# A change to a kernel

A Trainium2 kernel in raw Bass. Each change is traced through the code before it is run; then its result is given, and at the end why.

## The inputs

From the reference program:

~~~python
D_MODEL = 1024
BATCH = 1
SEQ = 256
DEPTH = 2
N_MIXERS = 2
CONV_WIDTH = 3
MLA_HEADS = 8
Q_LORA = 384
KV_LORA = 256
QK_NOPE = 128
QK_ROPE = 64
QK_HEAD = QK_NOPE + QK_ROPE
V_HEAD = 128
ROPE_THETA = 10000.0
ATTN_BLOCK = 128
PEER_HEADS = 8
PEER_KEYS = 128
PEER_EXPERTS = PEER_KEYS * PEER_KEYS
PEER_DKEY = 256
PEER_HALF = PEER_DKEY // 2
PEER_TOPK = 16
PEER_CHUNK = 128
NORM_EPS = 1e-6
kernel_name = "hybrid_shortconv_mla_peer_adaln"
_drawn_inputs = setup_inputs
def setup_inputs(seed: int = 0) -> dict:
    key = jax.random.key(seed)
    ks = jax.random.split(key, 24)
    f32 = jnp.float32
    n_conv = (DEPTH + N_MIXERS - 1) // N_MIXERS
    n_mla = DEPTH // N_MIXERS
    D = D_MODEL
    def nrm(k, shape, std):
        return jax.random.normal(k, shape, f32) * std
    def gain(k, shape):
        return 1.0 + 0.02 * jax.random.normal(k, shape, f32)
    x = jax.random.normal(ks[0], (BATCH, SEQ, D), f32)
    c = jax.random.normal(ks[1], (BATCH, D), f32)
    positions = jnp.broadcast_to(jnp.arange(SEQ, dtype=jnp.int32)[None, :], (BATCH, SEQ))
    return {
        "x": x,
        "c": c,
        "positions": positions,
        "tok_norm": gain(ks[2], (DEPTH, D)),
        "ch_norm": gain(ks[3], (DEPTH, D)),
        "ada_w": nrm(ks[4], (DEPTH, D, 6 * D), 0.5 * D ** -0.5),
        "ada_b": nrm(ks[5], (DEPTH, 6 * D), 0.02),
        "conv_in_w": nrm(ks[6], (n_conv, D, 3 * D), D ** -0.5),
        "conv_w": nrm(ks[7], (n_conv, CONV_WIDTH, D), CONV_WIDTH ** -0.5),
        "conv_out_w": nrm(ks[8], (n_conv, D, D), D ** -0.5),
        "mla_in_w": nrm(ks[9], (n_mla, D, Q_LORA + KV_LORA + QK_ROPE), D ** -0.5),
        "q_a_norm": gain(ks[10], (n_mla, Q_LORA)),
        "kv_a_norm": gain(ks[11], (n_mla, KV_LORA)),
        "q_b_w": nrm(ks[12], (n_mla, Q_LORA, MLA_HEADS * QK_HEAD), Q_LORA ** -0.5),
        "kv_b_w": nrm(ks[13], (n_mla, KV_LORA, MLA_HEADS * (QK_NOPE + V_HEAD)), KV_LORA ** -0.5),
        "q_norm": gain(ks[14], (n_mla, QK_HEAD)),
        "k_norm": gain(ks[15], (n_mla, QK_HEAD)),
        "mla_out_w": nrm(ks[16], (n_mla, MLA_HEADS * V_HEAD, D), (MLA_HEADS * V_HEAD) ** -0.5),
        "peer_q_w": nrm(ks[17], (DEPTH, D, PEER_HEADS * PEER_DKEY), D ** -0.5),
        "peer_subkeys": nrm(ks[18], (DEPTH, PEER_HEADS, 2, PEER_KEYS, PEER_HALF), PEER_HALF ** -0.5),
        "peer_u": nrm(ks[19], (DEPTH, PEER_EXPERTS, D), D ** -0.5),
        "peer_v": nrm(ks[20], (DEPTH, PEER_EXPERTS, D), 0.5),
    }
def setup_inputs(seed=0):
    import zlib
    import numpy as np
    out = dict(_drawn_inputs(seed))
    spreads = {}
    factors = {'tok_norm': 3.017,
     'ch_norm': 19.67,
     'q_a_norm': 8.0,
     'kv_a_norm': 8.0,
     'q_norm': 8.0,
     'k_norm': 8.0}
    for name, (base, spread) in spreads.items():
        noise = np.random.default_rng([zlib.crc32(name.encode()), seed]).standard_normal(out[name].shape)
        drawn = base * np.exp(spread * noise) if base else spread * noise
        out[name] = __import__('jax').numpy.asarray(drawn.astype(out[name].dtype))
    for name, factor in factors.items():
        out[name] = (out[name] * factor).astype(out[name].dtype)
    return out
~~~

## The kernel

This version passes the check below. Parts that the changes do not touch are left out, as marked.

~~~python
from contextlib import ExitStack
import numpy as np
import concourse.bass as bass
from concourse import mybir
F32 = mybir.dt.float32
F32R = mybir.dt.float32r
BF16 = mybir.dt.bfloat16
F16 = mybir.dt.float16
U32 = mybir.dt.uint32
I32 = mybir.dt.int32
ALU = mybir.AluOpType
ACT = mybir.ActivationFunctionType
AX = mybir.AxisListType
P = 128
D = 1024
KB = D // P
T = 256
TT = T // P
HEADS = 8
Q_LORA, KV_LORA, ROPE, NOPE, VH = 384, 256, 64, 128, 128
HALF_ROPE = ROPE // 2
QB, KVB = Q_LORA // P, KV_LORA // P
KEYS, TOPK = 128, 16
PAIRS = 2 * HEADS
SEL = HEADS * TOPK
# ... lines 26 to 32 stand in the diff
GROUPS = T // GT
G_SCALE = 2.0 ** 14
NEG = -3.0e38
C_ID, C_ONE, C_MASK, C_ROW, C_IOTA, C_ROWCOL, C_FREQ = 0, 128, 256, 640, 1152, 1168, 1172
C_N = 1176
V_TOK, V_CH, V_ADAB, V_CONV, V_QA, V_KVA, V_QN, V_KN = 0, 16, 32, 128, 152, 155, 157, 160
V_N = 164
STAGES = [("conv_in", 24), ("conv_out", 8), ("sel0", 32), ("ahead0", 16), ("mix0", 192), ("last0", 32),
# ... lines 41 to 43 left out
for _name, _count in [("conv_in", 24), ("conv_out", 8), ("peer_q0", 16), ("mla_in", 7), ("q_b", 6), ("k_b", 4),
# ... lines 45 to 56 left out
def program(nc, xT_in, c_in, pos_in, vec_in, con_in, ada_in, pan_in, key_in, iota_in, u_in, v_in, out):
    ctx = ExitStack()
    with ctx:
        def sb(name, shape, dt=F32):
            return ctx.enter_context(nc.sbuf_tensor(name, shape, dt))
        def sem(name):
            return ctx.enter_context(nc.semaphore(name))
        xT = sb("xT", [P, KB * T])
        con = sb("con", [P, C_N])
        vec = sb("vec", [P, V_N])
# ... lines 67 to 80 stand in the diff
        ia_t = sb("ia_t", [P, T], BF16)
        ib_t = sb("ib_t", [P, T], BF16)
        g32_t = sb("g32_t", [P, T])
        gh_t = sb("gh_t", [P, T], F16)
        gl_t = sb("gl_t", [P, T], F16)
        hot_b = sb("hot_b", [P, 2, KEYS * GT], BF16)
        hot_a = sb("hot_a", [P, 2, QUART * GT], BF16)
        hot_gh = sb("hot_gh", [P, 2, QUART * GT], F16)
        hot_gl = sb("hot_gl", [P, 2, QUART * GT], F16)
        w32 = sb("w32", [P, 2 * T])
        wt_hi = sb("wt_hi", [P, 2, 2 * T], F32R)
        wt_lo = sb("wt_lo", [P, 2, 2 * T], F32R)
        zero = sb("zero", [P, P], F32R)
# ... lines 94 to 101 left out
        top_i = ring_g[:, 5632:6144].bitcast(U32).rearrange("p (t n) -> p t n", t=TT)
        best_v = ring_g[:, 6144:6400].rearrange("p (t n) -> p t n", t=TT)
        best_p = ring_g[:, 6400:6656].bitcast(U32).rearrange("p (t n) -> p t n", t=TT)
        gate = ring_g[:, 6656:6912].rearrange("p (t n) -> p t n", t=TT)
        topi = ring_g[:, 6912:6976].bitcast(U32)
        bestp = ring_g[:, 6976:7008].bitcast(U32)
        dec_u = ring_g[:, 7040:7296].bitcast(U32).rearrange("p (x n) -> p x n", x=2)
# ... lines 109 to 114 stand in the diff
        conv_t = arena[:, 3072:3072 + T]
        qn = arena[:, 0:2048]
        qr = arena[:, 2048:3072]
        kn = arena[:, 3072:5120]
        kr = arena[:, 5120:6144]
        vv = arena[:, 6144:8192]
        sqn = arena[:, 8192:10240]
        sqr = arena[:, 10240:11264]
        rot = arena[:, 11264:12288]
        qz = arena[:, 12288:16384]
        kraw = act32[:, 0:512]
        lat = act32[:, 512:512 + 5 * T]
        smax = sb("smax", [P, 2, 2])
        ssum = sb("ssum", [P, 2, 2])
        topv = arena[:, 0:TT * 2 * TOPK]
        work = arena[:, 256:256 + TT * P]
        cand = arena[:, 512:512 + TT * 256]
        cwork = arena[:, 1024:1024 + TT * 256]
        bestv = arena[:, 1536:1536 + TT * TOPK]
# ... lines 134 to 140 left out
        ps = [ctx.enter_context(nc.psum_tensor(f"bank{b}", [P, 512], F32)) for b in range(8)]
        PAN = ps[0:2]
        STAT = ps[2]
        SC = ps[3:5]
# ... lines 145 to 156 left out
        hi_done = sem("panel_hi_ready")
        lo_done = sem("panel_lo_ready")
        pan_done = sem("panel_multiplied")
# ... lines 160 to 165 stand in the diff
        sum_ready = sem("square_sums_ready")
        rms_ready = sem("rms_ready")
        f32_ready = sem("activations_f32_ready")
        act_hi_ready = sem("activations_hi_ready")
        act_ready = sem("activations_split")
        sc_done = sem("key_scores_ready")
        sc_used = sem("key_scores_used")
        sc_seen = sem("key_scores_seen")
# ... lines 174 to 177 left out
        hot_ready = sem("one_hots_ready")
# ... lines 179 to 208 left out
        block = ctx.enter_context(nc.Block())
# ... lines 210 to 213 left out
        @block.sync
        def _(sp):
            def load(src, index, stage, j, unroll=0, it=0, width=D):
                slot, _, _, n = ring(stage, j, unroll, it)
                sp.wait_ge(lo_done, n)
                sp.dma_start(raw[:, slot, 0:width], src[bass.ds(index, 1), :, 0:width].rearrange("o p n -> p (o n)")
# ... lines 220 to 229 stand in the diff
                    for p in range(2):
                        load(pan_in, it * 2 + (DENSE[f"peer_q{l}"] + p), f"sel{l}", 2 * p, 4, it)
                        load(u_in, it * 2 + (k0 + p), f"sel{l}", 2 * p + 1, 4, it)
                with sp.Fori(0, 4) as it:
                    for j in range(4):
                        load(u_in, it * 4 + (k0 + 16 + j), f"ahead{l}", j, 4, it)
                for q in range(3):
                    with sp.Fori(0, 8) as it:
                        for e in range(4):
# ... lines 239 to 246 stand in the diff
            sp.dma_start(crow[:], c_in.partition_broadcast(P)).then_inc(s_const, 16)
            sp.dma_start(vec[:], vec_in).then_inc(s_const, 16)
# ... lines 249 to 266 stand in the diff
                load_panel("mla_in", j)
            sp.wait_ge(x_ready, 2)
            sp.dma_start(posi, pos_in.partition_broadcast(P)).then_inc(s_pos, 16)
            for j in range(RAW, 7):
                load_panel("mla_in", j)
            for j in range(6):
                load_panel("q_b", j, width=2 * Q_LORA)
            for j in range(4):
                load_panel("k_b", j, width=2 * KV_LORA)
            for j in range(2):
                load_panel("v_b", j)
            with sp.Fori(0, 2) as it:
                for j in range(4):
                    load_panel("mla_out", j, 4, it)
            sp.wait_ge(act_ready, 6)
            sp.dma_start(keys, key_in[1]).then_inc(s_key, 16)
            load_experts(1)
            sp.wait_ge(x_ready, 4)
            sp.dma_start(out, xT[:]).then_inc(s_out, 16)
            sp.wait_ge(s_out, 16)
        @block.tensor
        def _(pe):
# ... lines 289 to 296 left out
            def wait_panel(stage, j, unroll=0, it=0):
                _, half, _, n = ring(stage, j, unroll, it)
# ... lines 299 to 301 left out
            def full_panel(stage, j, unroll=0, it=0):
                half = wait_panel(stage, j, unroll, it)
                product(PAN[j % 2][:, 0:T], half, 0, KB, 0).then_inc(pan_done, 1)
# ... lines 305 to 309 left out
            def wait_split(stage, j, unroll, it):
                _, half, _, n = ring(stage, j, unroll, it)
                pe.wait_ge(lo_done, n + RAW)
                return half
            def u_panel(l, stage, j, unroll, it, nth, bank):
                half = wait_split(stage, j, unroll, it)
                pe.wait_ge(pan_read[l], nth)
                product(bank[:, 0:T], half, 0, KB, 0).then_inc(pan_done, 1)
            def v_panel(stage, j, unroll, it, par, e):
                half = wait_split(stage, j, unroll, it)
# ... lines 320 to 327 left out
            def scatter(l, par, count):
                pe.wait_ge(hot_ready, count)
                pe.wait_ge(g_read, count)
# ... lines 331 to 337 left out
            def peer(l):
# ... lines 339 to 341 left out
                with pe.Fori(0, 8) as it:
                    for p in range(2):
# ... lines 344 to 346 left out
                        pe.wait_ge(sc_used, it * 2 + (16 * l + p + 1))
# ... lines 348 to 350 left out
                        mm.then_inc(sc_done, 1)
                for t in range(TT):
                    pe.wait_ge(dec_done, TT * l + t + 1)
                    for n, src in enumerate((eab[:, (2 * t) * SEL:(2 * t + 1) * SEL],
                                             eab[:, (2 * t + 1) * SEL:(2 * t + 2) * SEL], gate[:, t, :])):
                        mm = pe.transpose(GB[t][:, n * P:(n + 1) * P], src, ident)
                    mm.then_inc(idx_done, 1)
                with pe.Fori(0, 4) as it:
                    for j in range(4):
                        scatter(l, j % 2, it * 4 + (64 * l + j + 1))
                        u_panel(l, f"ahead{l}", j, 4, it, it * 4 + (33 + j), PAN[j % 2])
                for n in range(4):
                    pe.matmul(YB[n][:], zero[:], act_hi[:, 0:512], start=True, stop=False, skip_group_check=True)
                for q in range(3):
                    with pe.Fori(0, 8) as it:
                        for s in range(2):
                            j = 64 * q + 4 * s
# ... lines 368 to 375 stand in the diff
                        pe.wait_ge(wt_ready, it * 2 + (64 * l + 48 + s + 1))
                        v_panel(f"last{l}", 2 * s, 4, it, s, 0)
                        v_panel(f"last{l}", 2 * s + 1, 4, it, s, 1)
                pe.wait_ge(y_copied, l + 1)
                for t in range(TT):
                    for g in range(2):
                        if 2 * t + g >= 2:
                            pe.wait_ge(yt_added, 4 * l + 2 * t + g - 1)
                        for k in range(4):
                            o = t * D + (4 * g + k) * P
# ... lines 386 to 388 left out
            def attention():
# ... lines 390 to 401 left out
                for j in range(6):
                    half = wait_panel("q_b", j)
                    product(PAN[j % 2][:, 0:T], half, 0, QB, 0)
                    product(PAN[j % 2][:, T:2 * T], half, Q_LORA, QB, 0).then_inc(pan_done, 1)
                for j in range(4):
                    half = wait_panel("k_b", j)
                    product(PAN[j % 2][:, 0:T], half, 0, KVB, QB)
                    product(PAN[j % 2][:, T:2 * T], half, KV_LORA, KVB, QB).then_inc(pan_done, 1)
# ... lines 410 to 419 left out
                for i in range(8):
# ... lines 421 to 423 left out
                    for e in range(2):
# ... lines 425 to 427 left out
                        for x in range(2):
                            row = (h % 4) if i < 4 else 0
# ... lines 430 to 472 left out
            pe.sem_inc(pan_done, 2)
            pe.sem_inc(g_done, 2)
# ... lines 475 to 488 left out
        def _(act):
            def split_hi(stage, j, unroll=0, it=0, width=D):
                slot, half, count, n = ring(stage, j, unroll, it)
                act.wait_ge(landed[slot], count)
                act.wait_ge(pan_done, n)
                nc.scalar.copy(w_hi[:, half, 0:width], raw[:, slot, 0:width]).then_inc(hi_done, 1)
            def split_act(n, src, width):
                act.wait_ge(f32_ready, n)
                nc.scalar.copy(act_hi[:, 0:width], src).then_inc(act_hi_ready, 1)
# ... lines 498 to 504 left out
            def gelu(l, stage, j, unroll, it, bank, slot):
                act.wait_ge(pan_done, ring(stage, j, unroll, it)[3] + 2)
                nc.scalar.activation(ring_g[:, bass.ds(slot * T, T)], bank[:, 0:T], ACT.Gelu).then_inc(pan_read[l], 1)
            def copy_gates(quarter, par, count, token0):
                act.wait_ge(g_done, count + 2)
# ... lines 510 to 512 left out
            def split_weighted(par, count):
                act.wait_ge(w_mul, count)
                nc.scalar.copy(wt_hi[:, par, :], w32[:]).then_inc(wt_hi_ready, 1)
            def peer(l):
                normalise(2 * l + 2)
                split_act([3, 7][l], act32, KB * T)
                act.sem_inc(pan_read[l], 2)
                with act.Fori(0, 8) as it:
                    for p in range(2):
                        split_hi(f"sel{l}", 2 * p + 1, 4, it)
                        act.wait_ge(pan_done, ring(f"sel{l}", 2 * p, 4, it)[3] + 2)
                        nc.scalar.copy(q_sb[:, p, :], PAN[0][:, 0:T]).then_inc(pan_read[l], 1)
                        split_hi(f"sel{l}", 2 * p + 2, 4, it)
                        gelu(l, f"sel{l}", 2 * p + 1, 4, it, PAN[1], it * 2 + p)
                act.wait_ge(gate_in, l + 1)
                nc.scalar.activation(gate, gate, ACT.Exp).then_inc(gate_exp, 1)
                with act.Fori(0, 4) as it:
                    for j in range(4):
# ... lines 531 to 557 stand in the diff
                i.then_inc(y_copied, 1)
            act.sem_inc(g_read, 2)
            act.wait_ge(s_const, 80)
            nc.scalar.activation(crow[:], crow[:], ACT.Silu).then_inc(s_silu, 1)
            split_hi("conv_in", 0)
# ... lines 563 to 565 left out
            with act.Fori(0, 2) as it:
                for j in range(12):
                    split_hi("conv_in", j + 1, 12, it)
            split_act(2, act32, KB * T)
            with act.Fori(0, 2) as it:
# ... lines 571 to 596 left out
            for i in range(8):
# ... lines 598 to 605 left out
                nc.scalar.activation(rms[:], (OV, STAT)[i % 2][:], ACT.Sqrt, bias=eps[:], scale=1.0 / QK_HEAD
                                     ).then_inc(head_rms, 1)
            for i in range(HEADS + 1):
                if i < HEADS:
                    act.wait_ge(s_masked, i + 1)
                    for t, (c0, c1) in enumerate(((0, P), (P, 3 * P))):
                        e = nc.scalar.activation(s_sb[:, i % 2, c0:c1], s_sb[:, i % 2, c0:c1], ACT.Exp,
                                                 bias=smax[:, i % 2, t:t + 1], scale=float(QK_HEAD) ** -0.5,
                                                 accum_out=ssum[:, i % 2, t:t + 1])
                    e.then_inc(p_exp, 1)
                if i >= 1:
                    act.wait_ge(p_tr, i)
                    nc.scalar.copy(pT[:, (i - 1) % 2, :], TR[(i - 1) % 2][:, 0:384]).then_inc(p_copied, 1)
            split_act(6, act32, KB * T)
            with act.Fori(0, 2) as it:
# ... lines 621 to 626 stand in the diff
                slot, half, _, n = ring(stage, j, unroll, it)
                dve.wait_ge(hi_done, n)
                dve.tensor_tensor(w_lo[:, half, 0:width], raw[:, slot, 0:width], w_hi[:, half, 0:width].bitcast(F32),
                                  ALU.subtract).then_inc(lo_done, 1)
            def split_act(n, src, width):
                dve.wait_ge(act_hi_ready, n)
                dve.tensor_tensor(act_lo[:, 0:width], src, act_hi[:, 0:width].bitcast(F32), ALU.subtract
                                  ).then_inc(act_ready, 1)
            def wait_product(stage, j, unroll=0, it=0):
# ... lines 636 to 651 stand in the diff
                                         op0=ALU.add, op1=ALU.mult)
                dve.wait_ge(rms_ready, n)
                dve.reciprocal(rstd[:, 0:T], rms[:, 0:T])
                dve.drain()
                dve.tensor_tensor(act32.rearrange("p (k t) -> p k t", t=T), xT[:].rearrange("p (k t) -> p k t", t=T),
                                  rstd[:, 0:T].unsqueeze(1).broadcast_to([P, KB, T]), ALU.mult)
                dve.drain()
                for k in range(KB):
                    i = dve.tensor_scalar(act32[:, k * T:(k + 1) * T], act32[:, k * T:(k + 1) * T], gain[:, k:k + 1],
                                          mod[:, sh + k:sh + k + 1], ALU.mult, ALU.add)
                i.then_inc(f32_ready, 1)
            def add_to_x(stage, l, last_count):
                dve.sem_inc(evac[stage], 2)
                with dve.Fori(0, 2) as it:
                    for j in range(4):
                        split_lo(stage, j + 1, 4, it)
                        wait_product(stage, j, 4, it)
                        xk = xT[:, bass.ds((it * 4 + j) * T, T)]
                        dve.scalar_tensor_tensor(out=xk, in0=PAN[j % 2][:, 0:T],
                                                 scalar=mod[:, bass.ds(it * 4 + (j + mod_col(l, 2)), 1)], in1=xk,
# ... lines 672 to 678 stand in the diff
                for t in range(TT):
                    dve.max_index(idx[t][:, 0:8], vals[t][:, 0:8], src[t])
                for t in range(TT):
# ... lines 682 to 687 stand in the diff
                dve.drain()
                for t in range(TT):
                    dve.max_index(idx[t][:, 8:16], vals[t][:, 8:16], spare[t])
            def select(l):
# ... lines 692 to 721 stand in the diff
                                  ).then_inc(gate_in, 1)
                for t in tiles:
                    dve.tensor_scalar(dec_u[:, 0, :], best_p[:, t, :], 4, None, ALU.logical_shift_right)
                    dve.tensor_scalar(dec_u[:, 1, :], best_p[:, t, :], 15, None, ALU.bitwise_and)
                    dve.tensor_copy(tif, top_i[:, t, :])
                    dve.drain()
                    dve.tensor_copy(dec_f, dec_u.rearrange("p x n -> p (x n)"))
                    for x in range(2):
                        dve.drain()
                        e4 = eq.rearrange("p (h k j) -> p h k j", h=HEADS, k=TOPK)
                        place = dec_f[:, x * SEL:(x + 1) * SEL].rearrange("p (h k) -> p h k", k=TOPK)
                        dve.tensor_tensor(e4, place.unsqueeze(3).broadcast_to([P, HEADS, TOPK, TOPK]),
                                          con[:, C_IOTA:C_IOTA + TOPK].unsqueeze(1).unsqueeze(1)
                                          .broadcast_to([P, HEADS, TOPK, TOPK]), ALU.is_equal)
                        dve.drain()
                        key = tif.rearrange("p (h x j) -> p h x j", h=HEADS, x=2)[:, :, x, :]
                        dve.tensor_tensor(e4, e4, key.unsqueeze(2).broadcast_to([P, HEADS, TOPK, TOPK]), ALU.mult)
# ... lines 739 to 741 left out
                    if t == 0:
                        dve.wait_ge(gate_exp, l + 1)
                        dve.tensor_reduce(esum, hk(gate), AX.X, ALU.add)
# ... lines 745 to 747 left out
                        dve.tensor_tensor(hk(gate), hk(gate), esum.unsqueeze(2).broadcast_to([P, TT * HEADS, TOPK]),
                                          ALU.mult)
                    dve.drain()
                    dve.sem_inc(dec_done, 1)
                for t in tiles:
                    dve.wait_ge(idx_done, TT * l + t + 1)
                    c = slice(t * P, (t + 1) * P)
                    dve.tensor_copy(ia_t[:, c], GB[t][:, 0:P])
                    dve.tensor_copy(ib_t[:, c], GB[t][:, P:2 * P])
                    dve.tensor_scalar(g32_t[:, c], GB[t][:, 2 * P:3 * P], G_SCALE, None, ALU.mult)
                dve.drain()
                dve.tensor_copy(gh_t[:], g32_t[:])
# ... lines 760 to 776 stand in the diff
                dve.tensor_tensor(w32[:], ring_g[:, bass.ds(slot * T, 2 * T)], arena[:, bass.ds(key * T, 2 * T)],
                                  ALU.mult).then_inc(w_mul, 1)
            def split_weighted(par, count):
                dve.wait_ge(wt_hi_ready, count)
                dve.tensor_tensor(wt_lo[:, par, :], w32[:], wt_hi[:, par, :].bitcast(F32), ALU.subtract
                                  ).then_inc(wt_ready, 1)
# ... lines 783 to 814 stand in the diff
                        for k in range(4):
                            kk = 4 * g + k
                            xk = xT[:, kk * T + t * P:kk * T + (t + 1) * P]
                            c = mod_col(l, 5) + kk
                            i = dve.scalar_tensor_tensor(out=xk, in0=GB[g][:, k * P:(k + 1) * P],
                                                         scalar=mod[:, c:c + 1], in1=xk, op0=ALU.mult, op1=ALU.add)
                        i.then_inc(yt_added, 1)
                dve.drain()
                dve.sem_inc(x_ready, 1)
# ... lines 824 to 828 left out
            def reduced(out_ap, shift):
                dve.tensor_scalar(tmp, ang, 1.0 / TWO_PI, shift / TWO_PI, ALU.mult, ALU.add)
# ... lines 831 to 835 left out
                src = ang
                for part in (PI_1, PI_2, PI_3):
                    dve.scalar_tensor_tensor(out=out_ap, in0=tmp, scalar=-part, in1=src, op0=ALU.mult, op1=ALU.add)
                    dve.drain()
                    src = out_ap
# ... lines 841 to 856 left out
            def attention():
# ... lines 858 to 867 left out
                dve.sem_inc(evac["mla_in"], 2)
# ... lines 869 to 875 left out
                dve.sem_inc(lat_in, 1)
# ... lines 877 to 887 left out
                dve.sem_inc(evac["q_b"], 2)
                for j in range(6):
                    split_lo("q_b", j + 1, width=2 * Q_LORA if j < 5 else 2 * KV_LORA)
                    wait_product("q_b", j)
                    dve.tensor_copy(arena[:, j * 2 * T:(j + 1) * 2 * T], PAN[j % 2][:]).then_inc(evac["q_b"], 1)
                dve.sem_inc(evac["k_b"], 2)
                for j in range(4):
                    split_lo("k_b", j + 1, width=2 * KV_LORA if j < 3 else D)
                    wait_product("k_b", j)
                    dve.tensor_copy(kn[:, j * 2 * T:(j + 1) * 2 * T], PAN[j % 2][:]).then_inc(evac["k_b"], 1)
# ... lines 898 to 904 left out
                for i in range(8):
# ... lines 906 to 908 left out
                    for e in range(2):
# ... lines 910 to 915 left out
                        for x in range(2):
                            c = slice((2 * x + h // 4) * T, (2 * x + h // 4 + 1) * T)
                            src = qr[r, c] if i < 4 else kraw[r, x * T:(x + 1) * T]
# ... lines 919 to 922 left out
                    if i == 3:
                        rotate(qr)
                        for h in range(HEADS):
                            z = qz[:, 2 * h * T:(2 * h + 2) * T].rearrange("p (x t) -> p x t", t=T)
                            src = rot.rearrange("p (x i t) -> p x i t", x=2, t=T)[:, :, h // 4, :]
# ... lines 928 to 931 left out
                dve.sem_inc(qk_ready, 1)
                for i in range(HEADS + 2):
# ... lines 934 to 943 left out
                    if 1 <= i <= HEADS:
# ... lines 945 to 948 left out
                        for t, (c0, c1) in enumerate(((0, P), (P, 3 * P))):
                            n = dve.tensor_scalar(s_sb[:, h % 2, c0:c1], s_sb[:, h % 2, c0:c1],
                                                  ssum[:, h % 2, t:t + 1], None, ALU.mult)
# ... lines 952 to 957 left out
                dve.sem_inc(f32_ready, 1)
                split_act(6, act32, KB * T)
                add_to_x("mla_out", 1, 3)
            dve.memset(eps[:], EPS)
            dve.memset(zero[:].bitcast(F32), 0.0)
# ... lines 963 to 973 stand in the diff
            dve.sem_inc(evac["conv_in"], 2)
            with dve.Fori(0, 2) as it:
                for b in range(4):
                    split_lo("conv_in", 3 * b + 1, 12, it)
                    wait_product("conv_in", 3 * b, 12, it)
                    dve.tensor_copy(c_sb, PAN[3 * b % 2][:, 0:T]).then_inc(evac["conv_in"], 1)
                    split_lo("conv_in", 3 * b + 2, 12, it)
                    dve.drain()
# ... lines 982 to 990 stand in the diff
                        dve.drain()
                        dve.scalar_tensor_tensor(out=conv_t, in0=u_pad[:, i:i + T], scalar=tap(i), in1=conv_t,
                                                 op0=ALU.mult, op1=ALU.add)
                    dve.drain()
# ... lines 995 to 1001 stand in the diff
            peer(0)
            attention()
            peer(1)
def shape_constants():
# ... lines 1006 to 1014 left out
    con[:, C_IOTA:C_IOTA + TOPK] = np.arange(TOPK)
# ... lines 1016 to 1018 left out
def kernel(x, c, positions, tok_norm, ch_norm, ada_w, ada_b, conv_in_w, conv_w, conv_out_w,
# ... lines 1020 to 1028 left out
    def packed(p, per):
        n, _, w = p.shape
# ... lines 1031 to 1039 left out
    conv_in = np.stack([ci[KB:2 * KB], ci[2 * KB:3 * KB], ci[0:KB]], 1).reshape(3 * KB, P, D)
# ... lines 1041 to 1052 left out
    vec = np.concatenate(
        [cols(tok_norm), cols(ch_norm), cols(ada_b), cols(conv_w[0]), cols(q_a_norm), cols(kv_a_norm),
         cols(q_norm[0][0:NOPE])] + ropes(q_norm[0]) + [cols(k_norm[0][0:NOPE])] + ropes(k_norm[0]), 1)
    vec = np.pad(vec, ((0, 0), (0, V_N - vec.shape[1])))
# ... lines 1057 to 1076 left out
~~~

## The check

Each version is built for the chip and then run in the instruction-level simulator with its race detector on. The run must end, and the outputs must be finite and agree with the reference within bounds. A version can fail by a data race, a semaphore race, a deadlock, NaN or inf, wrong values, a read of memory that it has not written, or a refusal by the build. The simulator fills memory that was never written with NaN and refuses most reads of bytes that still belong to an earlier tile.

## Change 1, to the kernel above

~~~diff
--- before.py
+++ after.py
@@ -26,7 +26,7 @@
 EPS = 1e-6
 QK_HEAD = NOPE + ROPE
 RAW = 4
-ADA = 2
+ADA = 8
 QUART = KEYS // 4
 AHEAD = QUART
 GT = 16
@@ -67,14 +67,14 @@
         eps = sb("eps", [P, 1])
         crow = sb("crow", [P, D])
         mod = sb("mod", [P, 96])
-        ada_sum = sb("ada_sum", [P, ADA])
+        ada_sum = sb("ada_sum", [P, 4])
         gain = sb("gain", [P, KB])
         raw = sb("raw", [P, RAW, D])
         w_hi = sb("w_hi", [P, 2, D], F32R)
         w_lo = sb("w_lo", [P, 2, D], F32R)
         act_hi = sb("act_hi", [P, KB * T], F32R)
         act_lo = sb("act_lo", [P, KB * T], F32R)
-        ada = sb("ada", [P, ADA, D])
+        ada1 = sb("ada1", [P, D])
         arena = sb("arena", [P, 2 * QUART * T])
         ring_g = sb("ring_g", [P, AHEAD * T])
         iota_x = sb("iota_x", [P, KEYS * GT], BF16)
@@ -109,6 +109,7 @@
         ang = ring_g[:, 7296:7552]
         tmp = ring_g[:, 7552:7808]
         posi = ring_g[:, 7808:8064].bitcast(I32)
+        ada = arena[:, 8192:8192 + ADA * D].rearrange("p (a d) -> p a d", d=D)
         sq = arena[:, 0:2048]
         c_sb = arena[:, 2048:2048 + T]
         u_pad = arena[:, 2560:2560 + T + 2]
@@ -160,6 +161,9 @@
         evac = {n: sem(f"evacuated_{n}") for n, _ in STAGES}
         ada_landed = [sem(f"ada_landed{i}") for i in range(ADA)]
         ada_used = sem("ada_rows_used")
+        ada1_landed = sem("ada1_landed")
+        ada1_used = sem("ada1_used")
+        ada_seen = sem("ada_slot_seen_free")
         s_silu = sem("silu_c_ready")
         x_ready = sem("x_ready")
         sq_ready = sem("squares_ready")
@@ -220,10 +224,6 @@
                              ).then_inc(landed[slot], 16)
             def load_panel(stage, j, unroll=0, it=0, width=D):
                 load(pan_in, it * unroll + (DENSE[stage] + j), stage, j, unroll, it, width)
-            def load_ada(row, slot):
-                sp.wait_ge(ada_used, row + 1)
-                sp.dma_start(ada[:, slot, :], ada_in[bass.ds(row, 1)].rearrange("o p n -> p (o n)")
-                             ).then_inc(ada_landed[slot], 16)
             def load_experts(l):
                 k0 = KEYS * l
                 with sp.Fori(0, 8) as it:
@@ -239,8 +239,6 @@
                             v = k0 + q * QUART + e
                             load(u_in, it * 4 + (v + AHEAD), f"mix{l}", 64 * q + 2 * e, 8, it)
                             load(v_in, it * 4 + v, f"mix{l}", 64 * q + 2 * e + 1, 8, it)
-                            if l == 0 and e % 2:
-                                load_ada(it * 2 + (48 + 16 * q + e // 2), e // 2)
                 with sp.Fori(0, 8) as it:
                     for j in range(4):
                         load(v_in, it * 4 + (k0 + 3 * QUART + j), f"last{l}", j, 4, it)
@@ -249,18 +247,13 @@
             sp.dma_start(xT[:], xT_in).then_inc(s_const, 16)
             sp.dma_start(con[:], con_in).then_inc(s_const, 16)
             sp.dma_start(iota_x[:], iota_in).then_inc(s_const, 16)
-            with sp.Fori(0, 8) as it:
-                for j in range(ADA):
-                    load_ada(it * 2 + j, j)
             with sp.Fori(0, 2) as it:
-                for b in range(4):
-                    for j in range(3):
-                        load_panel("conv_in", 3 * b + j, 12, it)
-                    for j in range(4):
-                        load_ada(it * 16 + (16 + 4 * b + j), j % 2)
+                for j in range(12):
+                    load_panel("conv_in", j, 12, it)
             with sp.Fori(0, 2) as it:
                 for j in range(4):
                     load_panel("conv_out", j, 4, it)
+            sp.wait_ge(ada_used, 48 + ADA)
             sp.dma_start(keys, key_in[0]).then_inc(s_key, 16)
             load_experts(0)
             for j in range(RAW):
@@ -368,8 +361,8 @@
                             u_panel(l, f"mix{l}", j, 8, it, it * 4 + (49 + 32 * q + 2 * s), PAN[0])
                             pe.wait_ge(wt_ready, it * 2 + (64 * l + 16 * q + s + 1))
                             v_panel(f"mix{l}", j + 1, 8, it, s, 0)
+                            u_panel(l, f"mix{l}", j + 2, 8, it, it * 4 + (50 + 32 * q + 2 * s), PAN[1])
                             scatter(l, s, it * 2 + (64 * l + 16 * (q + 1) + s + 1))
-                            u_panel(l, f"mix{l}", j + 2, 8, it, it * 4 + (50 + 32 * q + 2 * s), PAN[1])
                             v_panel(f"mix{l}", j + 3, 8, it, s, 1)
                 with pe.Fori(0, 8) as it:
                     for s in range(2):
@@ -531,27 +524,29 @@
                         split_hi(f"ahead{l}", j + 1, 4, it)
                         copy_gates(0, j % 2, it * 4 + (64 * l + j + 1), (it * 4 + j) * GT)
                         gelu(l, f"ahead{l}", j, 4, it, PAN[j % 2], it * 4 + (16 + j))
+                split_weighted(0, 64 * l + 1)
                 for q in range(3):
                     with act.Fori(0, 8) as it:
                         for s in range(2):
                             j = 64 * q + 4 * s
                             split_hi(f"mix{l}", j + 1, 8, it)
-                            split_weighted(s, it * 2 + (64 * l + 16 * q + s + 1))
                             gelu(l, f"mix{l}", j, 8, it, PAN[0], it * 4 + 2 * s)
                             split_hi(f"mix{l}", j + 2, 8, it)
                             split_hi(f"mix{l}", j + 3, 8, it)
+                            gelu(l, f"mix{l}", j + 2, 8, it, PAN[1], it * 4 + (2 * s + 1))
                             copy_gates(q + 1, s, it * 2 + (64 * l + 16 * (q + 1) + s + 1), (it * 2 + s) * GT)
-                            gelu(l, f"mix{l}", j + 2, 8, it, PAN[1], it * 4 + (2 * s + 1))
+                            split_weighted(1 - s, it * 2 + (64 * l + 16 * q + s + 2))
                             split_hi(f"mix{l}", j + 4, 8, it)
                 def last_body(it, end):
                     for s in range(2):
                         split_hi(f"last{l}", 2 * s + 1, 4, it)
-                        split_weighted(s, it * 2 + (64 * l + 48 + s + 1))
                         if not (end and s):
+                            split_weighted(1 - s, it * 2 + (64 * l + 48 + s + 2))
+                        if not (end and s and l):
                             split_hi(f"last{l}", 2 * s + 2, 4, it)
                 with act.Fori(0, 7) as it:
                     last_body(it, False)
-                last_body(7, l == 1)
+                last_body(7, True)
                 act.wait_ge(pan_done, ring(f"last{l}", 31)[3] + 2)
                 for n in range(4):
                     i = nc.scalar.copy(yrow[:, n * 512:(n + 1) * 512], YB[n][:])
@@ -621,6 +616,19 @@
                 for j in range(4):
                     split_hi("mla_out", j + 1, 4, it)
             peer(1)
+        @block.gpsimd
+        def _(pool):
+            with pool.Fori(0, 48 // ADA) as it:
+                for j in range(ADA):
+                    pool.wait_ge(ada_used, it * ADA + (j + 1))
+                    pool.sem_inc(ada_seen, 1)
+                    pool.dma_start(ada[:, j, :], ada_in[bass.ds(it * ADA + j, 1)].rearrange("o p n -> p (o n)")
+                                   ).then_inc(ada_landed[j], 16)
+            with pool.Fori(0, 48) as it:
+                pool.wait_ge(ada1_used, it + 1)
+                pool.sem_inc(ada_seen, 1)
+                pool.dma_start(ada1[:], ada_in[bass.ds(it + 48, 1)].rearrange("o p n -> p (o n)")
+                               ).then_inc(ada1_landed, 16)
         @block.vector
         def _(dve):
             def split_lo(stage, j, unroll=0, it=0, width=D):
@@ -636,16 +644,22 @@
                 dve.wait_ge(pan_done, ring(stage, j, unroll, it)[3] + 2)
             def mod_col(l, s):
                 return l * 48 + s * KB
-            def ada_block(m):
-                for j in range(ADA):
-                    dve.wait_ge(ada_landed[j], m * 16 + 16)
-                    dve.tensor_tensor_reduce(out=ada[:, j, :], in0=ada[:, j, :], in1=crow[:], scale=1.0, scalar=0.0,
-                                             op0=ALU.mult, op1=ALU.add, accum_out=ada_sum[:, j:j + 1]
+            def modulation(col, n):
+                dve.drain()
+                dve.tensor_tensor(mod[:, bass.ds(col, n)], ada_sum[:, 0:n], vec[:, bass.ds(col + V_ADAB, n)], ALU.add)
+                dve.drain()
+            def ada_rows(m, half, landings):
+                for j in range(4):
+                    slot = half * 4 + j
+                    dve.wait_ge(ada_landed[slot], landings)
+                    dve.tensor_tensor_reduce(out=ada[:, slot, :], in0=ada[:, slot, :], in1=crow[:], scale=1.0,
+                                             scalar=0.0, op0=ALU.mult, op1=ALU.add, accum_out=ada_sum[:, j:j + 1]
                                              ).then_inc(ada_used, 1)
-                dve.drain()
-                dve.tensor_tensor(mod[:, bass.ds(m * ADA, ADA)], ada_sum[:], vec[:, bass.ds(m * ADA + V_ADAB, ADA)],
-                                  ALU.add)
-                dve.drain()
+                modulation(m * 4, 4)
+            def ada1_row(n, j):
+                dve.wait_ge(ada1_landed, n * 16 + 16)
+                dve.tensor_tensor_reduce(out=ada1[:], in0=ada1[:], in1=crow[:], scale=1.0, scalar=0.0, op0=ALU.mult,
+                                         op1=ALU.add, accum_out=ada_sum[:, j:j + 1]).then_inc(ada1_used, 1)
             def normalise(n, l, g0, s0):
                 sh, sc = mod_col(l, s0), mod_col(l, s0 + 1)
                 dve.scalar_tensor_tensor(out=gain[:], in0=mod[:, sc:sc + KB], scalar=1.0, in1=vec[:, g0:g0 + KB],
@@ -672,7 +686,7 @@
                                                  op0=ALU.mult, op1=ALU.add).then_inc(evac[stage], 1)
                 dve.drain()
                 dve.sem_inc(x_ready, 1)
-            def top16(src, vals, idx, spare, after_read=None):
+            def top16_first(src, vals, idx, spare, after_read=None):
                 for t in range(TT):
                     dve.max(vals[t][:, 0:8], src[t])
                 dve.drain()
@@ -682,6 +696,7 @@
                     r = dve.match_replace(spare[t], vals[t][:, 0:8], src[t], NEG)
                 if after_read is not None:
                     r.then_inc(after_read, 1)
+            def top16_second(vals, idx, spare):
                 dve.drain()
                 for t in range(TT):
                     dve.max(vals[t][:, 8:16], spare[t])
@@ -692,30 +707,56 @@
                 tv = lambda t, p: topv[:, (t * 2 + p) * TOPK:(t * 2 + p + 1) * TOPK]
                 ti = lambda t, p: topi[:, (t * 2 + p) * TOPK:(t * 2 + p + 1) * TOPK]
                 tiles = range(TT)
-                with dve.Fori(0, 8) as it:
-                    for p in range(2):
-                        split_lo(f"sel{l}", 2 * p + 1, 4, it)
-                        split_lo(f"sel{l}", 2 * p + 2, 4, it)
-                        dve.wait_ge(sc_done, it * 2 + (16 * l + p + 1))
-                        dve.sem_inc(sc_seen, 1)
-                        top16([SC[p][:, t * P:(t + 1) * P] for t in tiles], [tv(t, p) for t in tiles],
-                              [ti(t, p) for t in tiles], [work[:, t * P:(t + 1) * P] for t in tiles], sc_used)
+                by_tile = lambda a: a.rearrange("p (t n) -> p t n", t=TT)
+                def half_first(p, count):
+                    dve.wait_ge(sc_done, count)
+                    dve.sem_inc(sc_seen, 1)
+                    dve.drain()
+                    top16_first([SC[p][:, t * P:(t + 1) * P] for t in tiles], [tv(t, p) for t in tiles],
+                                [ti(t, p) for t in tiles], [work[:, t * P:(t + 1) * P] for t in tiles], sc_used)
+                def half_second(p):
+                    top16_second([tv(t, p) for t in tiles], [ti(t, p) for t in tiles],
+                                 [work[:, t * P:(t + 1) * P] for t in tiles])
+                pairs = [cand[:, t * 256:(t + 1) * 256] for t in tiles]
+                pairs_left = [cwork[:, t * 256:(t + 1) * 256] for t in tiles]
+                bv16 = [bestv[:, t * TOPK:(t + 1) * TOPK] for t in tiles]
+                bp16 = [bestp[:, t * TOPK:(t + 1) * TOPK] for t in tiles]
+                def pairs_first():
                     dve.drain()
                     for t in tiles:
-                        dve.tensor_tensor(cand[:, t * 256:(t + 1) * 256].rearrange("p (a b) -> p a b", b=TOPK),
+                        dve.tensor_tensor(pairs[t].rearrange("p (a b) -> p a b", b=TOPK),
                                           tv(t, 0).unsqueeze(2).broadcast_to([P, TOPK, TOPK]),
                                           tv(t, 1).unsqueeze(1).broadcast_to([P, TOPK, TOPK]), ALU.add)
                     dve.drain()
-                    top16([cand[:, t * 256:(t + 1) * 256] for t in tiles],
-                          [bestv[:, t * TOPK:(t + 1) * TOPK] for t in tiles],
-                          [bestp[:, t * TOPK:(t + 1) * TOPK] for t in tiles],
-                          [cwork[:, t * 256:(t + 1) * 256] for t in tiles])
-                    dve.drain()
-                    by_tile = lambda a: a.rearrange("p (t n) -> p t n", t=TT)
-                    dve.tensor_copy(top_i[:, :, bass.ds(it * (2 * TOPK), 2 * TOPK)], by_tile(topi))
-                    dve.tensor_copy(best_v[:, :, bass.ds(it * TOPK, TOPK)], by_tile(bestv))
-                    dve.tensor_copy(best_p[:, :, bass.ds(it * TOPK, TOPK)], by_tile(bestp))
-                    dve.drain()
+                    top16_first(pairs, bv16, bp16, pairs_left)
+                def pairs_second(head):
+                    top16_second(bv16, bp16, pairs_left)
+                    dve.drain()
+                    dve.tensor_copy(top_i[:, :, bass.ds(head * (2 * TOPK), 2 * TOPK)], by_tile(topi))
+                    dve.tensor_copy(best_v[:, :, bass.ds(head * TOPK, TOPK)], by_tile(bestv))
+                    dve.tensor_copy(best_p[:, :, bass.ds(head * TOPK, TOPK)], by_tile(bestp))
+                    dve.drain()
+                def head_step(it, first):
+                    split_lo(f"sel{l}", 1, 4, it)
+                    if not first:
+                        half_first(1, it * 2 + 16 * l)
+                        half_second(1)
+                    split_lo(f"sel{l}", 2, 4, it)
+                    if not first:
+                        pairs_first()
+                    split_lo(f"sel{l}", 3, 4, it)
+                    if not first:
+                        pairs_second(it - 1)
+                    half_first(0, it * 2 + (16 * l + 1))
+                    split_lo(f"sel{l}", 4, 4, it)
+                    half_second(0)
+                head_step(0, True)
+                with dve.Fori(1, 8) as it:
+                    head_step(it, False)
+                half_first(1, 16 * l + 16)
+                half_second(1)
+                pairs_first()
+                pairs_second(HEADS - 1)
                 hk = lambda a: a.rearrange("p t (h k) -> p (t h) k", k=TOPK)
                 bv = hk(best_v)
                 dve.tensor_tensor(hk(gate), bv, bv[:, :, 0:1].broadcast_to([P, TT * HEADS, TOPK]), ALU.subtract
@@ -760,17 +801,19 @@
                 dve.drain()
                 dve.tensor_tensor(gl_t[:], g32_t[:], gh_t[:], ALU.subtract)
                 dve.drain()
-            def one_hots(quarter, par, count, token0):
+            each = lambda a, n, token0: a[:, bass.ds(token0, GT)].unsqueeze(1).broadcast_to([P, n, GT])
+            wide = lambda a: a.rearrange("p (b t) -> p b t", t=GT)
+            def second_key_hots(par, count, token0):
                 dve.wait_ge(g_done, count)
-                each = lambda a, n: a[:, bass.ds(token0, GT)].unsqueeze(1).broadcast_to([P, n, GT])
-                wide = lambda a: a.rearrange("p (b t) -> p b t", t=GT)
-                dve.tensor_tensor(wide(hot_b[:, par, :]), each(ib_t, KEYS), wide(iota_x[:]), ALU.is_equal)
-                dve.tensor_tensor(wide(hot_a[:, par, :]), each(ia_t, QUART),
+                dve.tensor_tensor(wide(hot_b[:, par, :]), each(ib_t, KEYS, token0), wide(iota_x[:]), ALU.is_equal)
+            def first_key_hots(quarter, par, token0):
+                dve.tensor_tensor(wide(hot_a[:, par, :]), each(ia_t, QUART, token0),
                                   wide(iota_x[:, quarter * QUART * GT:(quarter + 1) * QUART * GT]), ALU.is_equal)
                 dve.drain()
-                dve.tensor_tensor(wide(hot_gh[:, par, :]), wide(hot_a[:, par, :]), each(gh_t, QUART), ALU.mult)
-                dve.tensor_tensor(wide(hot_gl[:, par, :]), wide(hot_a[:, par, :]), each(gl_t, QUART), ALU.mult
-                                  ).then_inc(hot_ready, 1)
+                for part, g in ((hot_gh, gh_t), (hot_gl, gl_t)):
+                    i = dve.tensor_tensor(wide(part[:, par, :]), wide(hot_a[:, par, :]), each(g, QUART, token0),
+                                          ALU.mult)
+                i.then_inc(hot_ready, 1)
             def weigh(slot, key, count):
                 dve.drain()
                 dve.wait_ge(g_read, count)
@@ -783,32 +826,46 @@
             def experts(l):
                 with dve.Fori(0, 4) as it:
                     for j in range(4):
-                        one_hots(0, j % 2, it * 4 + (64 * l + j + 1), (it * 4 + j) * GT)
+                        second_key_hots(j % 2, it * 4 + (64 * l + j + 1), (it * 4 + j) * GT)
+                        first_key_hots(0, j % 2, (it * 4 + j) * GT)
                         split_lo(f"ahead{l}", j + 1, 4, it)
+                weigh(0, 0, 64 * l + 16 + 2)
+                split_weighted(0, 64 * l + 1)
+                def mix_body(q, it, end):
+                    for s in range(2):
+                        j = 64 * q + 4 * s
+                        token0 = (it * 2 + s) * GT
+                        split_lo(f"mix{l}", j + 1, 8, it)
+                        second_key_hots(s, it * 2 + (64 * l + 16 * (q + 1) + s + 1), token0)
+                        split_lo(f"mix{l}", j + 2, 8, it)
+                        first_key_hots(q + 1, s, token0)
+                        split_lo(f"mix{l}", j + 3, 8, it)
+                        if l == 0:
+                            ada1_row(it * 2 + (16 * q + s), s)
+                        if end and s:
+                            weigh(0, (q + 1) % 2 * QUART, 64 * l + 16 * (q + 2) + 2)
+                        else:
+                            weigh(it * 4 + (2 * s + 2), it * 4 + (q % 2 * QUART + 2 * s + 2), 64 * l + 16 * (q + 1) + 2)
+                        split_lo(f"mix{l}", j + 4, 8, it)
+                        split_weighted(1 - s, it * 2 + (64 * l + 16 * q + s + 2))
+                    if l == 0:
+                        modulation(it * 2 + (48 + 16 * q), 2)
                 for q in range(3):
-                    with dve.Fori(0, 8) as it:
-                        for s in range(2):
-                            j = 64 * q + 4 * s
-                            key = it * 4 + (q % 2 * QUART + 2 * s)
-                            weigh(it * 4 + 2 * s, key, 64 * l + 16 * (q + 1) + 2)
-                            split_lo(f"mix{l}", j + 1, 8, it)
-                            split_weighted(s, it * 2 + (64 * l + 16 * q + s + 1))
-                            one_hots(q + 1, s, it * 2 + (64 * l + 16 * (q + 1) + s + 1), (it * 2 + s) * GT)
-                            split_lo(f"mix{l}", j + 2, 8, it)
-                            split_lo(f"mix{l}", j + 3, 8, it)
-                            split_lo(f"mix{l}", j + 4, 8, it)
-                        if l == 0:
-                            ada_block(it + (24 + 8 * q))
+                    with dve.Fori(0, 7) as it:
+                        mix_body(q, it, False)
+                    mix_body(q, 7, True)
                 def last_body(it, end):
                     for s in range(2):
-                        weigh(it * 4 + 2 * s, it * 4 + (QUART + 2 * s), 64 * l + 64 + 2)
                         split_lo(f"last{l}", 2 * s + 1, 4, it)
-                        split_weighted(s, it * 2 + (64 * l + 48 + s + 1))
                         if not (end and s):
+                            weigh(it * 4 + (2 * s + 2), it * 4 + (QUART + 2 * s + 2), 64 * l + 64 + 2)
+                        if not (end and s and l):
                             split_lo(f"last{l}", 2 * s + 2, 4, it)
+                        if not (end and s):
+                            split_weighted(1 - s, it * 2 + (64 * l + 48 + s + 2))
                 with dve.Fori(0, 7) as it:
                     last_body(it, False)
-                last_body(7, l == 1)
+                last_body(7, True)
                 for t in range(TT):
                     for g in range(2):
                         dve.wait_ge(yt_done, 4 * l + 2 * t + g + 1)
@@ -963,11 +1020,13 @@
             dve.memset(u_pad[:, 0:2], 0.0).then_inc(s_eps, 1)
             dve.sem_inc(lo_done, RAW)
             dve.sem_inc(ada_used, ADA)
+            dve.sem_inc(ada1_used, 1)
             dve.sem_inc(sc_used, 2)
             dve.wait_ge(s_const, 80)
             dve.wait_ge(s_silu, 1)
-            with dve.Fori(0, 8) as it:
-                ada_block(it)
+            with dve.Fori(0, 2) as it:
+                for half in range(2):
+                    ada_rows(it * 2 + half, half, it * 16 + 16)
             normalise(1, 0, V_TOK, 0)
             split_act(1, act32, KB * T)
             split_lo("conv_in", 0)
@@ -982,9 +1041,9 @@
                     wait_product("conv_in", 3 * b + 1, 12, it)
                     dve.tensor_tensor(u_pad[:, 2:2 + T], PAN[(3 * b + 1) % 2][:, 0:T], c_sb, ALU.mult
                                       ).then_inc(evac["conv_in"], 1)
-                    ada_block(it * 8 + (8 + 2 * b))
                     split_lo("conv_in", 3 * b + 3, 12, it)
                     dve.drain()
+                    ada_rows(it * 4 + (4 + b), b % 2, it * 32 + (16 * (b // 2) + 48))
                     tap = lambda i: vec[:, bass.ds(it * 4 + (V_CONV + i * KB + b), 1)]
                     dve.tensor_scalar(conv_t, u_pad[:, 0:T], tap(0), None, ALU.mult)
                     for i in (1, 2):
@@ -995,7 +1054,7 @@
                     wait_product("conv_in", 3 * b + 2, 12, it)
                     dve.tensor_tensor(act32[:, bass.ds((it * 4 + b) * T, T)], PAN[(3 * b + 2) % 2][:, 0:T], conv_t,
                                       ALU.mult).then_inc(evac["conv_in"], 1)
-                    ada_block(it * 8 + (9 + 2 * b))
+            dve.drain()
             dve.sem_inc(f32_ready, 1)
             split_act(2, act32, KB * T)
             add_to_x("conv_out", 0, 1)
~~~

### Trace

1. Hunks in order.
 - `ADA` goes from 2 to 8.
 - `ada_sum` becomes `[P, 4]`; the `ada` tensor is replaced by `ada1` `[P, D]`.
 - `ada` becomes a view of arena columns 8192 to 16383.
 - Semaphores `ada1_landed`, `ada1_used` and `ada_seen` are added; there are eight `ada_landed`.
 - SP loses `load_ada` and gains `sp.wait_ge(ada_used, 48 + ADA)` before the first `keys` load.
 - PE issues `u_panel(... j + 2 ...)` into `PAN[1]` before `scatter`.
 - ACT runs `split_weighted` one pair ahead and the second `gelu` before `copy_gates`.
 - A Pool block issues the ada rows.
 - DVE gets `modulation`, `ada_rows` and `ada1_row`, a pipelined `select`, divided one-hots, and `weigh` one pair ahead.
 - The start and the conv loop use the new calls.

2. Does the view fit? The arena has 2*32*256 = 16384 columns, and 8192 + 8*1024 = 16384. The printed conv views `sq`, `c_sb`, `u_pad` and `conv_t` end at 3328, so they are disjoint. Some view definitions, `keys` among them, are left out. SBUF use falls: `ada` gave up 8192 bytes per partition and `ada1` takes 4096.

3. Ada row counts. DVE puts 8 on `ada_used`. Pool waits for `it * ADA + (j + 1)`: 1 to 8 pass at once, then 9 needs row 0 consumed. `ada_rows(it * 2 + half, half, it * 16 + 16)` takes m=0 from slots 0–3 at 16, m=1 from 4–7 at 16, m=2 and m=3 at 32. In conv, it=0, b=0 is m=4 at 48; b=2 is m=6 at 64; it=1, b=0 is m=8 at 80; b=3 is m=11 at 96. Six landings per slot give 96. One transfer per slot semaphore is in flight, so the Trainium skill's DMA page warning about two DMAs sharing one semaphore is not met. The last total is 8 + 48 = 56, exactly SP's wait, so `keys` cannot overwrite a live row wherever it lies.

4. Are the mod columns ready in time? `normalise(1, 0, V_TOK, 0)` needs columns 0–15, and m=0..3 writes them. Conv writes 16–47 before `conv_out` and peer 0. The mix loop takes `it * 2 + (16 * q + s)`, rows 0 to 47 of the second set, from DRAM row `it + 48`. `modulation(it * 2 + (48 + 16 * q), 2)` writes 48 to 95. Drains surround the add, so `ada_sum` is neither read early nor overwritten early.

5. The `ada1` buffer. Pool waits for `it + 1` with 1 preset, so row n+1 is fetched only after row n's reduce has completed its in-place write. DVE waits for `n * 16 + 16`. Nothing circular arises: Pool depends only on earlier DVE work. It is an F32 to F32 copy, which the GpSimd queue may issue.

6. Was a drain lost in conv? The second `ada_block` used to end with drains before `f32_ready`; the new `dve.drain()` replaces them. `u_pad` is still followed by `dve.drain()` before its taps, with `ada_rows` after it.

7. Select, by hand. At it=0 the order is panels 1, 2, 3, `half_first(0, 16l+1)`, panel 4, `half_second(0)`. At it=1 it is panel 5, `half_first(1, 16l+2)`, `half_second(1)`, panel 6, `pairs_first`, panel 7, `pairs_second(0)`, then the new first half at 16l+3. After the loop the count is 16l+16. Each count is the score it names. `sc_used` starts at 2; PE's third score needs 3, which `half_first(0)` of it=0 supplies.

8. Can select deadlock through the splits? Panel 3's `split_hi` follows the gelu of panel 1 on ACT, whose product needs only low half 1. Panel 7 follows gelu 5, and low half 5 heads the same body. Score 3 needs `sc_used` 4, given before low half 6. No wait points forward. The order inside PE lines 344–350 is partly left out; either placement of score and u panel clears these waits.

9. Is a select buffer overwritten while live? `tv(·,0)` and `ti(·,0)` of head it-1 are read by `pairs_first` and copied by `pairs_second(it - 1)` before `half_first(0)` rewrites them. `work` is consumed by each `half_second`, which starts with a drain, before the next first half. Splitting the function therefore keeps every chain drained.

10. The weigh pipeline. Let k = 2*it + s. The initial `weigh(0, 0, 64 * l + 16 + 2)` waits for 16 copies plus the preset 2. Body k then makes pair k+1: k=0 slot 2, k=7 (it=3, s=1) slot 16, k=14 slot 30, and k=15 wraps to slot 0 of the other key half at `64 * l + 16 * (q + 2) + 2`. For q=2 that is 64l+66, all copies. `split_weighted` counts k+2 match PE's wait for pair k at k+1. The last body skips only the non-existent pair 64.

11. Does the wrap wait close a cycle? At k=15 it needs copy 15, hence scatter 15, hence `hot_ready` from `first_key_hots`, earlier in the same DVE body. PE reaches that scatter after u j, v j+1 and u j+2. These need low halves j+1 and j+2, issued earlier, and `wt_ready` for pair 15, made at the end of body 14. ACT's preceding `split_hi` j+3 needs only product j+1. The chain is acyclic.

12. Buffers behind it. `w32` is rewritten by weigh k+1 after DVE `split_weighted` k, which waited on ACT's read. ACT writes `wt_hi` of pair k+1 after gelu j+2 of body k, so the v panels of k-1, earlier on PE, are complete. In `last`, `split_hi` 2k+1 waits for product 2k-1, the last reader of that parity; low parts follow through `wt_hi_ready`.

13. Could gelu overwrite a ring slot before weigh reads it? Gelu k writes slots 2k and 2k+1 after ACT's `split_weighted` k, which waited on `w_mul` for that read. In the other direction, slot 31 is read at body 14 of the next quarter, after DVE has met a `wt_hi_ready` set after its gelu. Copies of quarter q+1 fill the half last read by quarter q-1, whose last weigh ACT has already waited for.

14. PE's swap. `u_panel` j+2 needs `pan_read` 50 at k=0, q=0: 2+32+16. `PAN[1]` then belongs to PE. At k=1 it needs 52, met by body 0's two gelus. ACT's order gelu then copy matches PE's u then scatter.

15. One-hots: `hot_b` is written after the `g_done` wait, and `hot_ready` is on the final product, after a drain. The l=0 tail keeps splitting into `mla_in` through `not (end and s and l)`.

16. Weighing: no printed line yields a fault. The riskiest access is the ada view over arena columns that `keys` and later the gates may use; `sp.wait_ge(ada_used, 48 + ADA)` closes it for `keys`, and the gates come after. The remaining doubt lies in left-out aliases and in `it - 1` as an offset. The forecast is a pass.

Verdict before the run: it passes the check (chance of passing: 84 in 100).

### Result

The version passed the check.

## Why change 1 passed

A near version failed with a data race:

~~~text
RaceCondition: Single-core race (core 0)
READ(ring_g) without proper synchronization with prior op WRITE(ring_g) which is DVE instruction #196, but this READ is only synchronized with DVE instructions through #195.
Prior Instruction I-7204 : DVE TensorTensor out=[dt.float32@ring_g_set:R[DVE_tmp_7211][[8192, 128], [1, 256]]] in=[dt.float32@bank1_set:[[512, 128], [1, 256]], dt.float32@arena_set+3072:[[16384, 128], [1, 256]]] op=AluOpType.mult  update:S[evacuated_conv_in]++1
Current Instruction I-5193 : ACT TensorCopy wait:S[activations_f32_ready]>=2 out=[dt.float32r@act_hi_set:[[2048, 128], [1, 2048]]] in=[dt.float32@ring_g_set:[[8192, 128], [1, 2048]]]  update:S[activations_hi_ready]++1
~~~

From that version to this one:

~~~diff
--- before.py
+++ after.py
@@ -1055,4 +1055,5 @@
                     dve.tensor_tensor(act32[:, bass.ds((it * 4 + b) * T, T)], PAN[(3 * b + 2) % 2][:, 0:T], conv_t,
                                       ALU.mult).then_inc(evac["conv_in"], 1)
+            dve.drain()
             dve.sem_inc(f32_ready, 1)
             split_act(2, act32, KB * T)
~~~

The place most easily broken was the end of the conv loop. There the last DVE product writes `act32[:, bass.ds((it * 4 + b) * T, T)]`, and its increment goes to `evac["conv_in"]`. The signal ACT waits for is a separate `dve.sem_inc(f32_ready, 1)`. Before the change, `ada_block(it * 8 + (9 + 2 * b))` stood between them and ended in drains. The change removes that call and puts `dve.drain()` directly before `sem_inc`.

The near version differs only by lacking that drain. Its message names the pair: I-7204, the DVE TensorTensor that multiplies `bank1` by the arena at column 3072 (`conv_t`) into `ring_g` and updates `evacuated_conv_in`, and I-5193, the ACT copy into `act_hi` that waits for `activations_f32_ready` >= 2. ACT's read was synchronized with DVE only through #195, while the write is #196.

The deciding rule comes from the message and a skill page together: the PSUM page says an increment on a sequencer-only instruction can fire while the prior engine instruction is in flight, and that a standalone barrier needs a drain. Elsewhere `sp.wait_ge(ada_used, 48 + ADA)` keeps `keys` behind all 48 arena rows: 8 preset plus 48 reduces is 56.

On a chip. No chip run of this version is shown, and a pass in the simulator leaves that open.

The trace in hindsight. The forecast was right. Step 6 decided it: it found that the removed `ada_block` had supplied the drains before `f32_ready` and that the new `dve.drain()` replaces them. Its closing weight went elsewhere, since step 16 ranked the ada view as the riskiest access.

The counts hold when recounted: in step 10, 64l+16(q+2)+2 at q=2 is 64l+66, and in step 3, six landings of 16 per slot give 96.

Step 2 left the `keys` view open and step 8 left PE lines unseen; the pass settles both for the simulator, along with `it - 1` as an offset.

To carry over. When a change removes a block between an engine's last write and a standalone `sem_inc` that publishes it, check whether that block held the drain, and that an explicit drain, or a wait by that engine that covers the write, still stands between the write and the increment.
